# A change to a kernel

A Trainium2 kernel in raw Bass. Each change is traced through the code before it is run; then its result is given, and at the end why.

## The inputs

From the reference program:

~~~python
D_MODEL = 1024
BATCH = 1
SEQ = 512
DEPTH = 2
N_MIXERS = 2
N_HGRN_LAYERS = (DEPTH + 1) // 2
N_DSA_LAYERS = DEPTH // 2
HGRN_EXPAND = 128
HGRN_HEADS = D_MODEL // HGRN_EXPAND
HGRN_DK = HGRN_EXPAND
HGRN_DV = D_MODEL // HGRN_HEADS
HGRN_CHUNK = 32
ATT_HEADS = 16
ATT_HEAD_DIM = D_MODEL // ATT_HEADS
ATT_KV_HEADS = 2
ATT_GROUP = ATT_HEADS // ATT_KV_HEADS
IDX_HEADS = 8
IDX_HEAD_DIM = 64
TOPK_MAX = 256
Q_BLOCK = 128
DSA_SPLITS = (ATT_HEADS * ATT_HEAD_DIM, ATT_KV_HEADS * ATT_HEAD_DIM, ATT_KV_HEADS * ATT_HEAD_DIM,
              IDX_HEADS * IDX_HEAD_DIM, IDX_HEAD_DIM, IDX_HEADS)
DSA_IN_WIDTH = sum(DSA_SPLITS)
REL_BUCKETS = 32
REL_MAX_DIST = 128
D_FF = 2816
CONV_WIDTH = 3
EPS = 1e-6
NEG_BIG = -1e30
TINY = 1e-30
N_MIXERS_2 = 3
GRID_W = 64
N_HEADS = 16
HEAD_DIM = D_MODEL // N_HEADS
N_KV_HEADS = 4
ROPE_THETA = 10000.0
HY_ORDER = 2
HY_EMB_DIM = 33
HY_FILTER_WIDTH = 64
HY_FAST_DECAY = 0.3
HY_SLOW_DECAY = 1.5
HY_TARGET = 1e-2
S5_GROUP = 16
def setup_inputs(seed=0):
    out = dict(first_inputs(seed))
    for name, value in second_inputs(seed + 1).items():
        if name != "x":
            out[name + "_2"] = value
    return out
def setup_inputs(seed=0):
    import zlib
    import numpy as np
    out = dict(_drawn_inputs(seed))
    spreads = {}
    factors = {'rel_bias': 4.501,
     'ffn_conv_b': 3.834,
     'norm1_g_2': 4.652,
     'norm2_g_2': 6.547,
     'final_g_2': 2.957,
     'attn_q_gain_2': 8.0,
     'attn_k_gain_2': 8.0,
     'hy_conv_b_2': 4.749,
     'hy_f_b1_2': 4.105,
     'hy_f_b2_2': 3.017,
     'hy_f_freq_2': 8.0,
     'ffn_conv_b_2': 8.0}
    for name, (base, spread) in spreads.items():
        noise = np.random.default_rng([zlib.crc32(name.encode()), seed]).standard_normal(out[name].shape)
        drawn = base * np.exp(spread * noise) if base else spread * noise
        out[name] = __import__('jax').numpy.asarray(drawn.astype(out[name].dtype))
    for name, factor in factors.items():
        out[name] = (out[name] * factor).astype(out[name].dtype)
    return out
~~~

## The kernel

This version passes the check below. Parts that the changes do not touch are left out, as marked.

~~~python
import math
from contextlib import ExitStack
import numpy as np
import concourse.bass as bass
from concourse import mybir
F = mybir.dt.float32
R = mybir.dt.float32r
ALU = mybir.AluOpType
ACTF = mybir.ActivationFunctionType
AX_X = mybir.AxisListType.X
MUL, ADD, SUB = ALU.mult, ALU.add, ALU.subtract
L = 512
D = 1024
NT = D // 128
# ... lines 15 to 17 left out
EPS = 1e-6
# ... lines 19 to 24 left out
GROUPS = ((0, 4), (4, 8), (8, 11))
ACT_RING = 10
NE, NADA = 4, 7
STAT, OTHER, OB, HB = 7, 3, 3, 7
OBANK = 5
LEVEL_BANKS = (2, 4, 5, 6)
ORDER = [0, 1, 2, 3, None, 4, 5, 6, 7, 8]
LAG = 2
FFN_R = (2, 6, 11, 15)
# ... lines 34 to 40 stand in the diff
def second_bank(r, j):
    return 6 if j == 6 else 3 if NEXT[r][0].startswith("ffn") else 1
def logit_bank(u, e):
# ... lines 44 to 53 left out
ADA = {0: (0, 0, 6), 1: (0, 6, 6), 2: (1, 0, 12)}
# ... lines 55 to 62 left out
    at = 0
# ... lines 64 to 124 left out
    def then_inc(self, sem, by):
        return self
# ... lines 127 to 131 left out
    def wait_ge(self, sem, value):
        if self.e is not None and self.seen.get(sem, 0) < value:
            self.seen[sem] = value
            self.e.wait_ge(sem, value)
    @property
    def matmul(self):
        return self.e.matmul if self.e else nothing
# ... lines 139 to 142 left out
    def activation(self):
        return self.e.activation if self.e else nothing
# ... lines 145 to 151 left out
    def tensor_tensor(self):
        return self.e.tensor_tensor if self.e else nothing
    @property
    def tensor_scalar(self):
        return self.e.tensor_scalar if self.e else nothing
    @property
    def scalar_tensor_tensor(self):
        return self.e.scalar_tensor_tensor if self.e else nothing
# ... lines 160 to 166 left out
    def reciprocal(self):
        return self.e.reciprocal if self.e else nothing
# ... lines 169 to 187 left out
    def mark(self, name, *events, by=1):
        self.total[name] = self.total.get(name, 0) + by
        for event in events:
            self.value[event] = (name, self.total[name])
        self.newest[name.split("_")[0]] = (name, self.total[name])
        return (self.handles[name] if self.handles else None), by
    def end(self, engine, stage):
        self.value["end", stage, engine] = self.newest[engine]
    def at(self, *event):
        if self.counted is None:
            return None, 0
        name, value = self.counted[event]
        return self.handles[name], value
# ... lines 201 to 206 left out
        placed, at = [], 0
# ... lines 208 to 271 left out
def build(nc, A, out):
    ctx = ExitStack()
    with ctx:
        names = [0]
        def sb(shape, dt=F, stack=ctx):
            names[0] += 1
            return stack.enter_context(nc.sbuf_tensor(f"sb{names[0]}", list(shape), dt))
        banks8 = ctx.enter_context(nc.psum_tensor("ps", [128, 8, 512], F))
        ps = [banks8[:, b, :] for b in range(8)]
        FB = (4, 5, 6, 7)
        factor, factor_2 = banks8[:, 4:8, 0:128], banks8[:, 4:8, 128:256]
# ... lines 283 to 290 left out
        ident, ones = sb([128, 128]), sb([128, 128])
        quad = sb([128, 4, L])
        sq, ht = ([quad[:, 2 * i + n, :] for n in range(2)] for i in range(2))
        rb = [sb([128, L]) for _ in range(2)]
        eps, warm = sb([128, 1]), sb([128, 1])
# ... lines 296 to 301 left out
        g1c = sb([128, 8])
        lbt = sb([128, 4, 8])
        scratch = nc.dram_tensor("bias_by_distance", (16, 128, 640), F, kind="Internal")
# ... lines 305 to 307 left out
        with ExitStack() as st:
            H = Memory()
# ... lines 310 to 323 left out
        with ExitStack() as st:
            S = Memory()
# ... lines 326 to 367 left out
        def v(name, i=0, n=1):
            a, m = VEC[name]
            assert i + n <= m
            return vec[:, a + i:a + i + n]
# ... lines 372 to 387 left out
        Y.first = [t.rearrange("p (t c) -> p t c", t=4) for t in (Y.A4b[:, :], acc4[:, :], whf[fw["i"] % NW][:, 0:1024])]
# ... lines 389 to 400 left out
        def conv_weights(n):
            if n in (0, 1):
                wt = lambda tap, tile: v("cw0", 132 * n + 44 * tap + tile)
                bias = lambda tile: v("cb0", 44 * n + tile)
# ... lines 405 to 416 left out
        def alternate(t, n, first, second, step=1):
# ... lines 418 to 427 left out
        mark, at = signals.mark, signals.at
        def pe_program(pe):
            mark, at, end = signals.mark, signals.at, signals.end
            freed = [None] * 8
            def wait_bank(b):
                for event in freed[b] or ():
                    pe.wait_ge(*at(*event))
# ... lines 435 to 447 left out
            def project(sem, key, banks, done, then, tile=None, ready=None, rows=None, cols=(0, 1)):
                it = items[key]
                a, b = w_views(it)
                tile = tile or (lambda k: (hh[:, k, :], hl[:, k, :]))
                rows = rows or range(it["kt"])
                wait_weights(key)
                if rows[0] == 0:
                    for j in cols:
                        wait_bank(banks[j])
                for k in rows:
                    for event in ready(k):
                        pe.wait_ge(*at(*event))
                    for j in cols:
                        bk = banks[j]
                        c = slice(128 * j, 128 * j + 128)
                        last = k == it["kt"] - 1
                        m = product(ps[bk][:, :], [((a[:, k, c], b[:, k, c]), tile(k))], k == 0, last)
                        if last:
                            m.then_inc(*mark(sem, done[j], *([("used", key)] if j == 1 else [])))
                            freed[bk] = then[j]
            def project_half(key, j, half, bank, rows, ready, tile=None):
                it, hs = items[key], HALVES[half]
# ... lines 470 to 479 left out
            def project_tokens(key, c0, n, o, tt, ready):
                a, b = w_views(items[key])
                wait_weights(key)
                c = slice(128 * tt, 128 * tt + 128)
                for k in range(NT):
                    for event in ready(k):
# ... lines 486 to 494 stand in the diff
                pe.wait_ge(*at("inverse", *name))
                for tt in of:
                    p = slice(32 * tt, 32 * tt + 32)
                    wait_bank(FB[tt])
                    m = pe.matmul(ps[FB[tt]][:, to:to + 128], ones[p, :], rb[i][p, 0:128], start=True, stop=True, skip_group_check=True)
                m.then_inc(*mark("pe_stat", ("spread", *name)))
            def normalise(stage, i):
                spread(0, i, (stage,))
                for b in FB:
# ... lines 504 to 517 stand in the diff
                for j in range(2):
                    b = banks[1][j]
                    wait_bank(b)
                    project_half(key, j, 0, b, range(kt), ready, tile).then_inc(*mark(sem, ("res", r, 6 + j, 0)))
                    freed[b] = [("x", r, 6 + j, 0)]
# ... lines 523 to 536 left out
            def token_sums(squares, first, last, of):
                for tt in of:
                    m = pe.matmul(ps[STAT][:, tt:tt + 1], squares[:, 128 * tt:128 * tt + 128], ones[:, 0:1], start=first and tt == 0, stop=last,
                                  skip_group_check=True)
# ... lines 541 to 591 left out
            def halved_start(sem, r, keys, banks, done, then):
                stage, i = NEXT[r]
                ready = lambda half, k: [("h", stage, half, k, "hi"), ("h", stage, half, k, "lo")]
                for k in range(NT):
                    for n in range(2):
                        for j in range(2):
                            if k == 0:
                                wait_bank(banks[n][j])
                            project_half(keys[n], j, 0, banks[n][j], (k,), lambda k: ready(0, k))
                    if k == 2:
                        squared_half(r, 1)
                    elif k == 5:
                        spread_half(stage, i, 1)
                for n in range(2):
                    for k in range(NT):
                        for j in range(2):
                            m = project_half(keys[n], j, 1, banks[n][j], (k,), lambda k: ready(1, k))
# ... lines 609 to 623 stand in the diff
                        late()
                    names = [("res", r, 2 * n + i) for i in range(2)]
                    then = [[("x", r, 2 * n + i)] for i in range(2)]
                    if amid and n == 0:
                        rows, between = amid
                        project(sem, keys[n], banks[n % 2], names, then, tile=tile, ready=ready, rows=range(rows))
                        between()
                        project(sem, keys[n], banks[n % 2], names, then, tile=tile, ready=ready, rows=range(rows, NT))
                    elif n < len(begun):
                        project(sem, keys[n], banks[n % 2], names, then, tile=tile, ready=ready, rows=range(begun[n], NT))
# ... lines 634 to 637 left out
                    elif stats and n == 3:
                        project(sem, keys[n], banks[n % 2], names, then, tile=tile, ready=ready, cols=(0,))
                        squared(4)
                        squared(5)
                        project(sem, keys[n], banks[n % 2], names, then, tile=tile, ready=ready, cols=(1,))
# ... lines 643 to 807 left out
                    residual(sem, r0 + gi, [(stage, "down", gi, j) for j in range(4)], ((0, 1), (4, 5)),
                             lambda k: [("a", n, t0 + k, "hi"), ("a", n, t0 + k, "lo")],
                             tile=lambda k: (N.ah[:, (t0 + k) % ACT_RING, :], N.al[:, (t0 + k) % ACT_RING, :]),
                             stats=last, gain=n == 1, late=ada_last if last and n in ADA else None)
# ... lines 812 to 834 left out
            def attend(stage, logits, value, M, begun=0):
# ... lines 836 to 838 left out
                def turn(u):
                    keys = units[u][2]
                    for e in range(2):
                        b = turn_bank(u, e)
                        pe.wait_ge(*at("scaled", stage, u, e))
                        wait_bank(b)
                        for s in range(keys // 128):
                            c = slice(128 * s, 128 * s + 128)
                            m = pe.transpose(ps[b][:, c], M.P[2 * (u % 4) + e][:, c], ident[:, :])
                        m.then_inc(*mark(sem, ("turned", stage, u, e)))
                        freed[b] = [("pt", stage, u, e)]
                def values_of(u):
# ... lines 851 to 859 left out
                    for s in range(keys // 128):
                        for e in range(2):
                            m = pe.matmul(ps[OBANK][64 * e:64 * e + 64, q], value(j, s), M.PT[e][:, s, q], start=s == 0, stop=s == keys // 128 - 1,
                                          skip_group_check=True)
                    m.then_inc(*mark(sem, ("valued", stage, u), *([("value", stage, j)] if tt == 3 else [])))
                def values(j):
# ... lines 866 to 873 left out
                    for s in range(4):
                        q0 = 128 * s if stage == "dsa" else 0
                        for e in range(2):
                            m = pe.matmul(ps[OBANK][64 * e:64 * e + 64, q0:L], value(j, s), M.PT[e][:, s, q0:L], start=s == 0, stop=s == 3,
                                          skip_group_check=True)
# ... lines 879 to 894 left out
            def dsa():
# ... lines 896 to 951 left out
                    return m
                pe.wait_ge(*at("dv"))
# ... lines 954 to 965 stand in the diff
                def rotate_middle(n):
                    b1, b2 = ((4, 5), (6, 7))[n % 2]
# ... lines 968 to 970 left out
                    pe.wait_ge(*at("rot_sq", n))
# ... lines 972 to 977 left out
                    else:
                        pe.wait_ge(*at("pairs"))
                        for tt in range(4):
                            m = pe.matmul(ps[b1][:, 2 * tt:2 * tt + 2], sq[n % 2][:, 128 * tt:128 * tt + 128], T.pairs[:, :], start=True, stop=True,
                                          skip_group_check=True)
                    m.then_inc(*mark("pe_attn", ("rot_sum", n)))
# ... lines 984 to 986 left out
                    pe.matmul(ps[b2][:, :], T.perm[:, :], T.qg[n % 2][:, :], start=True, stop=True).then_inc(*mark("pe_attn", ("rot_perm", n)))
                    freed[b2] = [("rot_sin", n)]
                def rotate_end(n):
                    pe.wait_ge(*at("inverse", "rot", n))
# ... lines 991 to 997 left out
                    m.then_inc(*mark("pe_stat", ("spread", "rot", n)))
                def turn(new):
                    for n in waiting["end"]:
                        if n < 4:
                            rotate_end(n)
# ... lines 1003 to 1012 stand in the diff
                    if c0 == 0:
                        wait_bank(b)
                    m = project_tokens(("attn", "v"), 0, 256, ps[b][:, c0:c0 + 256], tt, ready)
                    if c0:
                        m.then_inc(*mark("pe_attn", ("av_mm", half), *([("used", ("attn", "v"))] if half else [])))
# ... lines 1018 to 1148 left out
            end("pe", "begin")
            normalise("hgrn", 0)
            hgrn()
# ... lines 1152 to 1158 stand in the diff
            ffn(3)
        def act_program(act):
            mark, at, end = signals.mark, signals.at, signals.end
# ... lines 1162 to 1175 left out
            def ahead(key):
                split(items[key]["i"] + NW)
            def rms(dst, bank, n, done, name):
                act.wait_ge(*at(*done))
                act.activation(dst, ps[bank][:, 0:dst.shape[1]], ACTF.Sqrt, bias=eps[:, 0:1], scale=1024.0 / n).then_inc(
                    *mark("act_stat", ("rms", *name)))
            def shifted(stage, shift, then=None):
                for j in range(NT):
                    t = ht[j % 2]
                    if shift is None:
                        act.wait_ge(*at("t", stage, j))
                        m = act.activation(hh[:, j, :], t[:, :], ACTF.Copy)
                    else:
                        act.wait_ge(*at("t", stage, j))
                        m = act.activation(hh[:, j, :], t[:, :], ACTF.Identity, bias=mod[:, shift + j:shift + j + 1])
                    m.then_inc(*mark("act_h", ("h", stage, j, "hi")))
                if then:
                    ahead(then)
# ... lines 1194 to 1199 stand in the diff
            def normalise(r, then, shift=None):
                stage, i = NEXT[r]
                rms_half(r, 0)
                squares_half(r, 6, 1)
                for half, hs in enumerate(HALVES):
                    for j in range(NT):
                        t, o = ht[j % 2][:, hs], hh[:, j, hs]
                        act.wait_ge(*at("t", stage, half, j))
                        if shift is None:
                            m = act.activation(o, t, ACTF.Copy)
                        else:
                            m = act.activation(o, t, ACTF.Identity, bias=mod[:, shift + j:shift + j + 1])
                        m.then_inc(*mark("act_h", ("h", stage, half, j, "hi"), *([("h", stage, j, "hi")] if half else [])))
                        if half == 0 and j == 1:
                            squares_half(r, 7, 1)
                        elif half == 0 and j == 4:
                            rms_half(r, 1)
                ahead(then)
# ... lines 1218 to 1225 stand in the diff
                for i in ((0, 1) if gain else (0,)):
                    g = v("final_norm", j) if i else 1.0
                    act.wait_ge(*at("x", r, j))
                    dst = (ht if i else sq)[1 if j in (0, 5, 7) else 0]
                    if j >= 6:
                        act.wait_ge(*at("sq_used", r, i, j - 2))
                    elif j == 5:
                        act.wait_ge(*at("sq_used", r, i, None))
                    elif j >= 2:
                        act.wait_ge(*at("acc", r, i, j - 1))
                    act.activation(dst[:, :], x[:, j, :], ACTF.Square, scale=g).then_inc(*mark("act_sq", ("sq", r, i, j)))
# ... lines 1237 to 1279 left out
            def hgrn():
# ... lines 1281 to 1315 left out
                def head_diagonal(h):
# ... lines 1317 to 1320 left out
                    for tt in range(4):
                        act.activation(rb[1][:, 128 * tt:128 * tt + 128], rb[0][:, 128 * (h % 2):128 * (h % 2) + 128], ACTF.Copy,
                                       scale=block_of[:, tt:tt + 1]).then_inc(*mark("act_stat", ("diagonal", h)))
# ... lines 1324 to 1327 left out
                def collect(h, n):
                    act.wait_ge(*at("scores", h, n))
                    if n < 7:
                        act.wait_ge(*at("collect", h, None))
                        bl = 1 << n
                        o, src = (t.rearrange("p (t q) -> p t q", t=4) for t in (H.S[h % 2][:, :], ps[level_bank(h, n)]))
# ... lines 1334 to 1465 left out
            def dsa(before):
                fence(before)
                def load_bias(j):
                    for h in (2 * j, 2 * j + 1):
                        src = bass.AP(tensor=scratch, offset=128 * 640 * h + 127, ap=[[639, 128], [1, 512]])
# ... lines 1471 to 1505 left out
                for c in range(4):
                    for i in range(2):
                        j, b = 2 * c + i, ((0, 1) if c % 2 else (2, 3))[i]
                        act.wait_ge(*at("dq_mm", j))
                        act.activation(S.q[:, j, :], ps[b][:, :], ACTF.Copy, scale=0.125).then_inc(*mark("act_dsa", ("dq", j)))
                    if c < 3:
                        ahead(("dsa", "q", c))
                def soften(u, e):
# ... lines 1514 to 1518 left out
                    act.activation(P, P, ACTF.Exp, bias=S.nm[:, c:c + 1], scale=1.0, accum_out=S.sm[:, c:c + 1]).then_inc(
                        *mark("act_dsa", ("exp", "dsa", u, e)))
                attend("dsa", S, soften)
# ... lines 1522 to 1533 stand in the diff
                def rotate(n, b, gain):
                    i = n % 2
                    act.wait_ge(*at("rot_mm", n))
                    if n >= 2:
                        act.wait_ge(*at("rot_t", n - 2))
                    act.activation(T.qg[i][:, :], ps[b][:, :], ACTF.Copy, scale=gain).then_inc(*mark("act_attn", ("rot_g", n)))
                    if n >= 2:
                        act.wait_ge(*at("rot_sum", n - 2))
                    act.activation(sq[i][:, :], ps[b][:, :], ACTF.Square).then_inc(*mark("act_attn", ("rot_sq", n)))
                def turn(new, banks, gain):
                    for n in waiting:
                        rms(rb[n % 2][:, 0:256] if n < 4 else T.rq[:, 8 * n - 32:8 * n - 24], ((4, 5), (6, 7))[n % 2][0], 64, ("rot_sum", n), ("rot", n))
                    waiting[:] = new
                    for i, n in enumerate(new):
                        rotate(n, banks[i], gain)
# ... lines 1549 to 1570 left out
            def hyena(before):
# ... lines 1572 to 1588 left out
                def tokens(i):
                    for half in range(2):
# ... lines 1591 to 1595 left out
                        src = ps[token_bank(i, half)][:, :].rearrange("p (t c) -> p t c", t=2)
# ... lines 1597 to 1657 left out
            normalise(1, ("hgrn", "out", 3))
            ffn(0, "hgrn")
            normalise(4, ("ffn0", "down", len(GROUPS) - 1, 3))
# ... lines 1661 to 1667 stand in the diff
            normalise(13, ("ffn2", "down", len(GROUPS) - 1, 3), 48)
            hyena("ffn2")
            normalise(14, ("hy", "out", 3), 72)
            ffn(3, "hy")
        def dve_program(dve):
# ... lines 1673 to 1676 left out
            def step(*name):
                return mark("dve_step", name)
# ... lines 1679 to 1685 left out
            def ahead(key):
                after = items[key]["i"] + NW
                if after < len(by_number) and not by_number[after]["special"]:
                    split_low(after)
# ... lines 1690 to 1692 left out
            def inverse(t, name):
                dve.wait_ge(*at("rms", *name))
                dve.reciprocal(t, t).then_inc(*mark("dve_stat", ("inverse", *name)))
            def blocks(t):
                return t.rearrange("p (t q) -> p t q", t=4)
            def shifted(stage, r, gain, shift, then=None, within=None):
                dve.wait_ge(*at("spread", stage))
                for j in range(NT + 1):
                    if j < NT:
                        dve.wait_ge(*at("x", r, j))
                        if j >= 2:
                            dve.wait_ge(*at("h", stage, j - 2, "lo"))
                        dve.scalar_tensor_tensor(blocks(ht[j % 2]), blocks(x[:, j, :]), gain(j), factor, MUL, MUL).then_inc(*mark("dve_h", ("t", stage, j)))
                    if j:
                        k = j - 1
                        dve.wait_ge(*at("h", stage, k, "hi"))
                        t, high = ht[k % 2], hh[:, k, :].bitcast(F)
                        if shift is None:
                            m = dve.tensor_tensor(hl[:, k, :], t[:, :], high, SUB)
                        else:
                            m = dve.scalar_tensor_tensor(hl[:, k, :], t[:, :], mod[:, shift + k:shift + k + 1], high, ADD, SUB)
                        m.then_inc(*mark("dve_h", ("h", stage, k, "lo")))
                        if k == 1 and within:
                            within()
                if then:
                    ahead(then)
            def normalise(stage, i, r, gain, shift=None, then=None, within=None):
                inverse(rb[i][:, 0:128], (stage,))
                shifted(stage, r, gain, shift, then, within)
            ended = {}
            def added(r, j, half):
                banks, scale = ended[r]
                hs, b = HALVES[half], banks[1 - half][j - 6] if r == LAST or half == 0 else second_bank(r, j)
                dve.wait_ge(*at("res", r, j, half))
                dve.wait_ge(*at("x", r - 1, j))
                if scale is None:
                    m = dve.tensor_tensor(x[:, j, hs], x[:, j, hs], ps[b][:, hs], ADD)
                else:
                    m = dve.scalar_tensor_tensor(x[:, j, hs], ps[b][:, hs], mod[:, scale + j:scale + j + 1], x[:, j, hs], MUL, ADD)
# ... lines 1732 to 1743 stand in the diff
                            if j >= 2:
                                dve.wait_ge(*at("h", stage, half, j - 2, "lo"))
                            dve.scalar_tensor_tensor(pieces(ht[j % 2][:, hs]), pieces(x[:, j, hs]), gain(j), own, MUL, MUL).then_inc(
                                *mark("dve_h", ("t", stage, half, j)))
                        if j:
# ... lines 1749 to 1751 left out
                            if shift is None:
                                m = dve.tensor_tensor(hl[:, k, hs], t, high, SUB)
                            else:
                                m = dve.scalar_tensor_tensor(hl[:, k, hs], t, mod[:, shift + k:shift + k + 1], high, ADD, SUB)
# ... lines 1756 to 1764 stand in the diff
                dve.tensor_scalar(g1c[:, :], mod[:, base + 8:base + 16], 1.0, None, ADD).then_inc(*step("g1", stage, 0))
                dve.wait_ge(*at("g1", stage, 0))
                dve.tensor_tensor(g1c[:, :], g1c[:, :], v(gain, 8 * layer, 8), MUL).then_inc(*step("g1", stage, 1))
                dve.wait_ge(*at("g1", stage, 1))
                normalise_halves(r, lambda j: g1c[:, j:j + 1], base, then)
            def accumulate(r, j, gain):
                for i in ((0, 1) if gain else (0,)):
                    one, total = ht if i else sq
                    dve.wait_ge(*at("sq", r, i, j))
                    if j > 1:
                        dve.wait_ge(*at("acc", r, i, j - 1))
                    dve.tensor_tensor(total[:, :], total[:, :], one[:, :], ADD).then_inc(*mark("dve_acc", ("acc", r, i, j)))
            def gained(j, hs, name):
                dve.wait_ge(*at("x", *((LAST, j) if len(name) == 2 else (LAST, *name[1:]))))
                dve.tensor_scalar(xg[:, j, hs], x[:, j, hs], v("final2", j), 32.0, MUL, MUL).then_inc(*mark("dve_x", name))
# ... lines 1780 to 1830 left out
                    dve.tensor_copy(x[:, j, :], ps[j % 4][:, :]).then_inc(*mark("dve_x", ("x", 0, j)))
# ... lines 1832 to 1923 left out
            def ffn(n, before):
# ... lines 1925 to 1927 left out
                scale = None if n < 2 else scale_of(stage)
                fence(before)
                def conv(cv, tile, b, dst, name):
                    dve.wait_ge(*at(name + "_0", n, tile))
                    found = taps(dst, ps[b], offset)
                    for k, (tap, o, i) in enumerate(found):
                        last = k == len(found) - 1
# ... lines 1935 to 1938 left out
                def ada_end(b):
                    layer, b0, blocks = ADA[n]
# ... lines 1941 to 1967 left out
                for gi, (p0, p1) in enumerate(GROUPS):
                    for p in range(p0, p1):
# ... lines 1970 to 1994 left out
                        if gi and p == p0:
                            residual(r0 + gi - 1, ((0, 1), (4, 5)), [(stage, "down", gi - 1, j) for j in range(4)], scale, stats=False)
                            ada(slot)
                            slot += 1
# ... lines 1999 to 2004 stand in the diff
                n, sem = len(units), f"dve_{stage}"
                def finish(j):
                    low(hl[:, j, :], ps[OBANK][:, :], hh[:, j, :], "dve_h", ("h", f"{stage}_o", j))
                for i in range(n + ALAG + 1):
# ... lines 2009 to 2011 left out
                    if 0 <= u < n:
# ... lines 2013 to 2015 left out
                        dve.reciprocal(M.rs[:, c], M.sm[:, c]).then_inc(*mark(sem, ("rs", stage, u)))
# ... lines 2017 to 2030 left out
            def dsa(before):
# ... lines 2032 to 2039 left out
                for tt in range(1, 4):
                    keys, o = 128 * (tt + 1), S.sel[tt]
                    for h in range(8):
                        dve.wait_ge(*at("relu", n))
                        src = S.relu[n % 2][:, 0:keys]
# ... lines 2045 to 2054 left out
                for tt in range(1, 4):
# ... lines 2056 to 2059 left out
                    for k in range(TOPK // 8):
                        dve.wait_ge(*at("left", tt, k))
                        dve.max(S.m8[:, :], o).then_inc(*step("eight", tt, k))
                        dve.wait_ge(*at("eight", tt, k))
                        dve.match_replace(o, S.m8[:, :], o, GONE).then_inc(*step("left", tt, k + 1))
                    dve.wait_ge(*at("left", tt, TOPK // 8))
                    dve.tensor_scalar(S.masked[tt], o, GONE, NEG, ALU.is_gt, MUL).then_inc(*mark("dve_dsa", ("sel", tt)))
                def soften(u):
# ... lines 2068 to 2070 left out
                    for e in range(2):
                        dve.wait_ge(*at("T", 2 * j + e))
                        dve.tensor_tensor_reduce(S.P[c + e][:, 0:keys], ps[logit_bank(u, e)][:, 0:keys],
                                                 S.T[(2 * j + e) % 4][:, 384 - 128 * tt:512], 1.0, -3e38, ADD, ALU.max, S.mx[:, c + e:c + e + 1]).then_inc(
                            *mark("dve_dsa", ("logits_read", "dsa", u, e)))
                    dve.wait_ge(*at("logits_read", "dsa", u, 1))
                    dve.tensor_scalar(S.nm[:, c:c + 2], S.mx[:, c:c + 2], -1.0, None, MUL).then_inc(*mark("dve_dsa", ("max", "dsa", u)))
# ... lines 2078 to 2106 stand in the diff
                def rotate_middle(n):
                    i = n % 2
                    b2 = ((4, 5), (6, 7))[i][1]
                    if n < 4:
                        inverse(rb[i][:, 0:256], ("rot", n))
                    else:
                        r, nr = (t[:, 8 * n - 32:8 * n - 24] for t in (T.rq, T.nrq))
                        inverse(r, ("rot", n))
                        dve.wait_ge(*at("inverse", "rot", n))
                        dve.tensor_scalar(nr, r, -4.0, None, MUL).then_inc(*step("minus", n))
# ... lines 2117 to 2131 left out
                def rotate_end(n):
# ... lines 2133 to 2136 left out
                    two = lambda t: t.rearrange("p (a q) -> p a q", a=2)
                    dve.tensor_tensor(two(T.kr[:, n, :]), two(T.t2[i][:, :]), wide, MUL).then_inc(*mark("dve_attn", ("rot", n)))
                def turn(new):
                    for n in waiting["end"]:
                        if n < 4:
                            rotate_end(n)
                    for n in waiting["middle"]:
                        rotate_middle(n)
                    waiting["end"], waiting["middle"] = waiting["middle"], new
# ... lines 2146 to 2229 left out
                    dve.tensor_tensor(dst[:, 0:2, :].rearrange("p a c -> p (a c)"), e[:, :], ps[bB][:, :], ADD).then_inc(*step(name, "sum", i, ft))
# ... lines 2231 to 2334 left out
            normalise_halves(1, lambda j: v("ffn_norm", j), None, ("hgrn", "out", 3))
            ffn(0, "hgrn")
            normalise_halves(4, lambda j: v("attn_norm", 8 + j), None, ("ffn0", "down", len(GROUPS) - 1, 3))
# ... lines 2338 to 2344 stand in the diff
            modulated(13, 1, "norm1", 0, ("ffn2", "down", len(GROUPS) - 1, 3))
            hyena("ffn2")
            modulated(14, 1, "norm2", 3, ("hy", "out", 3))
            ffn(3, "hy")
        def pool_program(pool):
# ... lines 2350 to 2353 left out
            def low(dst, src, high, sem, name):
                pool.wait_ge(*at(*name, "hi"))
                pool.tensor_tensor(dst, src, high.bitcast(F), SUB).then_inc(*mark(sem, (*name, "lo")))
            def low_weight(key):
                it = by_number[items[key]["i"] + NW]
                n, w = it["kt"] * it["n"], it["w"]
                pool.wait_ge(*at("hi", it["key"]))
                pool.tensor_tensor(wl[w][:, 0:n], raw[it["r"]][:, 0:n], wh[w][:, 0:n].bitcast(F), SUB).then_inc(*mark("pool_lo", ("lo", it["key"])))
# ... lines 2362 to 2385 left out
            def scale(stage, M):
# ... lines 2387 to 2392 left out
            def dsa():
                for key in ("kw",), ("kk",), ("v",), ("q", 0), ("q", 1), ("q", 2):
                    low_weight(("dsa", *key))
                scale("dsa", S)
# ... lines 2397 to 2402 stand in the diff
                fence(before)
                pool.wait_ge(*at("sine", 1))
# ... lines 2405 to 2419 left out
        def sp_program(sp):
# ... lines 2421 to 2454 left out
            for number_ in range(NRAW + NW, w0 + 6):
                weight(number_)
                first = 2 * (number_ - items["hgrn", "fq", 3]["i"])
# ... lines 2458 to 2562 left out
~~~

## The check

Each version is built for the chip and then run in the instruction-level simulator with its race detector on. The run must end, and the outputs must be finite and agree with the reference within bounds. A version can fail by a data race, a semaphore race, a deadlock, NaN or inf, wrong values, a read of memory that it has not written, or a refusal by the build. The simulator fills memory that was never written with NaN and refuses most reads of bytes that still belong to an earlier tile.

## Change 1, to the kernel above

~~~diff
--- before.py
+++ after.py
@@ -34,7 +34,8 @@
 UNITS = {"dsa": [(j, tt, 128 * (tt + 1)) for j in range(8) for tt in range(4)],
          "attn": [(j, tt, L) for j in range(8) for tt in range(4)]}
 ALAG = 3
-NEXT = {1: ("ffn0", 1), 4: ("dsa", 0), 5: ("ffn1", 1), 10: ("ffn2", 0), 13: ("hy", 1), 14: ("ffn3", 0)}
+NEXT = {1: ("ffn0", 1), 4: ("dsa", 0), 5: ("ffn1", 1), 8: ("attn", 1), 10: ("ffn2", 0), 13: ("hy", 1), 14: ("ffn3", 0)}
+TWICE, BOTH, FIRST = 8, (4, 6), (5, 7)
 HALVES = [slice(0, 256), slice(256, 512)]
 LAST, TURNED = 17, ((2, 3), (6, 4))
 BY_UNIT = {"dsa": False, "attn": True}
@@ -486,9 +487,9 @@
                         pe.wait_ge(*at(*event))
                     m = product(o, [((hh[:, k, c], hl[:, k, c]), (a[:, k, c0:c0 + n], b[:, k, c0:c0 + n]))], k == 0, k == NT - 1)
                 return m
-            def sums(bank, squares, first, last, of=range(4)):
+            def sums(bank, squares, first, last, of=range(4), c=0):
                 for tt in of:
-                    m = pe.matmul(ps[bank][32 * tt:32 * tt + 32, 0:128], ones[:, 0:32], squares[:, 128 * tt:128 * tt + 128],
+                    m = pe.matmul(ps[bank][32 * tt:32 * tt + 32, c:c + 128], ones[:, 0:32], squares[:, 128 * tt:128 * tt + 128],
                                   start=first, stop=last, skip_group_check=True)
                 return m
             def spread(to, i, name, of=range(4)):
@@ -504,14 +505,29 @@
                     freed[b] = [("t", stage, 7)]
             def spread_half(stage, i, half):
                 blocks = (2 * half, 2 * half + 1)
+                if stage == "attn":
+                    spread_pair(BOTH[half], rb[i], ("attn", half), blocks)
+                    freed[BOTH[half]] = [("t", stage, half, 7)]
+                    return
                 spread(0, i, (stage, half), blocks)
                 for tt in blocks:
                     freed[FB[tt]] = [("t", stage, half, 7)]
+            def spread_pair(bank, src, name, blocks):
+                pe.wait_ge(*at("inverse", *name))
+                wait_bank(bank)
+                for n, tt in enumerate(blocks):
+                    p = slice(32 * tt, 32 * tt + 32)
+                    if n:
+                        pe.wait_ge(*at("spread", *name, blocks[0]))
+                    pe.matmul(ps[bank][:, 128 * n:128 * n + 128], ones[p, :], src[p, 0:128], start=True, stop=True, skip_group_check=True).then_inc(
+                        *mark("pe_stat", ("spread", *name, tt)))
             def squared_half(r, half):
+                kinds = 2 if r == TWICE else 1
                 for j in (6, 7):
-                    pe.wait_ge(*at("sq", r, 0, j, half))
-                    sums(STAT, sq[j % 2], False, j == NT - 1, (2 * half, 2 * half + 1)).then_inc(
-                        *mark("pe_stat", ("sq_used", r, 0, j, half), *([("stat", r, half)] if j == NT - 1 else [])))
+                    for i in range(kinds):
+                        pe.wait_ge(*at("sq", r, i, j, half))
+                        sums(STAT, (sq, ht)[i][j % 2], False, j == NT - 1, (2 * half, 2 * half + 1), 128 * i).then_inc(
+                            *mark("pe_stat", ("sq_used", r, i, j, half), *([("stat", r, half)] if j == NT - 1 and i == kinds - 1 else [])))
             def halved_end(sem, r, key, banks, ready, tile, squared):
                 kt = items[key]["kt"]
                 stage, i = NEXT[r]
@@ -609,15 +625,21 @@
                             if k == NT - 1:
                                 m.then_inc(*mark(sem, done[n][j], *([("used", keys[n])] if j else [])))
                                 freed[banks[n][j]] = then[n][j]
+                    if r == TWICE and n == 0:
+                        freed[FIRST[1]] = [("rms", "final"), ("sum", 1)]
+                        for half in range(2):
+                            spread_pair(FIRST[half], rb[0], ("final",), (2 * half, 2 * half + 1))
+                            freed[FIRST[half]] = [("x", 9, 7)]
             def residual(sem, r, keys, banks, ready, tile=None, stats=True, gain=False, begun=(), amid=None, late=None):
                 def squared(j):
                     for i in ((0, 1) if gain else (0,)):
                         if j is None:
-                            wait_bank((STAT, OTHER)[i])
+                            if i == 0:
+                                wait_bank(STAT)
                             pe.wait_ge(*at("acc", r, i, 3))
                         else:
                             pe.wait_ge(*at("sq", r, i, j))
-                        sums((STAT, OTHER)[i], (ht if i else sq)[1 if j in (None, 5, 7) else 0], j is None, j == NT - 1).then_inc(
+                        sums(STAT, (ht if i else sq)[1 if j in (None, 5, 7) else 0], j is None and i == 0, j == NT - 1, c=128 * i).then_inc(
                             *mark("pe_stat", ("sq_used", r, i, j), *([("stat", r, i)] if j == NT - 1 else [])))
                 for n in range(4):
                     if late and n == 3:
@@ -954,12 +976,6 @@
                 done_of = attend("dsa", logits, lambda j, s: S.V[:, s, 64 * (j // 4):64 * (j // 4) + 64], S)
                 residual("pe_dsa", 5, [("dsa", "out", j) for j in range(4)], ((0, 1), (4, 5)), done_of, begun=(ALAG + 1,))
                 end("pe", "dsa")
-            def end_and_modulated():
-                freed[OTHER] = [("mean", "attn")]
-                spread(0, 1, ("attn",))
-                spread(128, 0, ("final",))
-                for b in FB:
-                    freed[b] = [("t", "attn", 7), ("x", 9, 7)]
             def attention():
                 ready = lambda k: [("h", "attn", k, "hi"), ("h", "attn", k, "lo")]
                 waiting = dict(middle=[], end=[])
@@ -1003,10 +1019,10 @@
                     for n in waiting["middle"]:
                         rotate_middle(n)
                     waiting["end"], waiting["middle"] = waiting["middle"], new
-                for g in range(2):
-                    project("pe_attn", ("attn", "kk", g), (0, 1) if g else (2, 3), [("rot_mm", 2 * g + i) for i in range(2)],
-                            [[("rot_sq", 2 * g + i)] for i in range(2)], ready=ready)
-                    turn([2 * g, 2 * g + 1])
+                halved_start("pe_attn", TWICE, [("attn", "kk", g) for g in range(2)], ((2, 3), (0, 1)),
+                             [[("rot_mm", 2 * g + i) for i in range(2)] for g in range(2)], [[[("rot_sq", 2 * g + i)] for i in range(2)] for g in range(2)])
+                turn([0, 1])
+                turn([2, 3])
                 for tt in range(4):
                     half, c0 = tt // 2, 256 * (tt % 2)
                     b = 2 + half
@@ -1152,7 +1168,6 @@
             ffn(0)
             dsa()
             ffn(1)
-            end_and_modulated()
             attention()
             ffn(2)
             hyena()
@@ -1194,6 +1209,12 @@
             def rms_half(r, half):
                 stage, i = NEXT[r]
                 p = slice(64 * half, 64 * half + 64)
+                if r == TWICE:
+                    act.wait_ge(*at("sum", half))
+                    act.activation(rb[i][p, 0:128], rb[i][p, 0:128], ACTF.Sqrt, scale=1024.0).then_inc(*mark("act_stat", ("rms", stage, half)))
+                    if half:
+                        rms(rb[0][:, 0:128], STAT, D, ("stat", r, 1), ("final",))
+                    return
                 act.wait_ge(*at("stat", r, half))
                 act.activation(rb[i][p, 0:128], ps[STAT][p, 0:128], ACTF.Sqrt, bias=eps[p, 0:1], scale=1024.0 / D).then_inc(
                     *mark("act_stat", ("rms", stage, half)))
@@ -1218,8 +1239,10 @@
             def squares_half(r, j, half):
                 hs = HALVES[half]
                 act.wait_ge(*at("x", r, j, half))
-                act.wait_ge(*at("sq_used", r, 0, j - 2))
-                act.activation(sq[j % 2][:, hs], x[:, j, hs], ACTF.Square).then_inc(*mark("act_sq", ("sq", r, 0, j, half)))
+                for i in range(2 if r == TWICE else 1):
+                    act.wait_ge(*at("sq_used", r, i, j - 2))
+                    act.activation((sq, ht)[i][j % 2][:, hs], x[:, j, hs], ACTF.Square, scale=v("final_norm", j) if i else 1.0).then_inc(
+                        *mark("act_sq", ("sq", r, i, j, half)))
             def squares(r, j, gain):
                 if j == 4:
                     act.activation(warm[:, :], eps[:, :], ACTF.Sqrt).then_inc(*mark("act_stat"))
@@ -1522,12 +1545,6 @@
                 ahead(("dsa", "q", 3))
                 residual(5, [("dsa", "out", j) for j in range(4)])
                 end("act", "dsa")
-            def end_and_modulated():
-                rms(rb[0][:, 0:128], STAT, D, ("stat", 8, 0), ("final",))
-                act.wait_ge(*at("mean", "attn"))
-                act.activation(rb[1][:, 0:128], rb[1][:, 0:128], ACTF.Sqrt, bias=eps[:, 0:1], scale=1024.0 * 1024.0 / D).then_inc(
-                    *mark("act_stat", ("rms", "attn")))
-                shifted("attn", 0, ("ffn1", "down", len(GROUPS) - 1, 3))
             def attention(before):
                 fence(before)
                 waiting = []
@@ -1661,7 +1678,7 @@
             dsa("ffn0")
             normalise(5, ("dsa", "out", 3))
             ffn(1, "dsa")
-            end_and_modulated()
+            normalise(TWICE, ("ffn1", "down", len(GROUPS) - 1, 3), 0)
             attention("ffn1")
             normalise(10, ("attn", "out", 3), 24)
             ffn(2, "attn")
@@ -1732,12 +1749,18 @@
                 m.then_inc(*mark("dve_x", ("x", r, j, half), *([("x", r, j)] if half else [])))
             def normalise_halves(r, gain, shift, then):
                 stage, i = NEXT[r]
+                if r == TWICE:
+                    both_norms(0)
                 inverse(rb[i][0:64, 0:128], (stage, 0))
                 added(r, 6, 1)
                 for half, hs in enumerate(HALVES):
                     own = banks8[:, FB[2 * half]:FB[2 * half] + 2, 0:128]
                     pieces = lambda t: t.rearrange("p (t q) -> p t q", t=2)
-                    dve.wait_ge(*at("spread", stage, half))
+                    if r == TWICE:
+                        own = pieces(ps[BOTH[half]][:, 0:256])
+                        dve.wait_ge(*at("spread", stage, half, 2 * half + 1))
+                    else:
+                        dve.wait_ge(*at("spread", stage, half))
                     for j in range(NT + 1):
                         if j < NT:
                             dve.wait_ge(*(at("x", r, j) if j < 6 else at("x", r, j, half)))
@@ -1756,9 +1779,14 @@
                             m.then_inc(*mark("dve_h", ("h", stage, half, k, "lo"), *([("h", stage, k, "lo")] if half else [])))
                             if half == 0 and k == 1:
                                 added(r, 7, 1)
-                            elif half == 0 and k == 4:
+                            elif half == 0 and k == 3 and r == TWICE:
+                                both_norms(1)
+                            elif half == 0 and k == (5 if r == TWICE else 4):
                                 inverse(rb[i][64:128, 0:128], (stage, 1))
-                ahead(then)
+                                if r == TWICE:
+                                    inverse(rb[0][:, 0:128], ("final",))
+                if then:
+                    ahead(then)
             def modulated(r, layer, gain, first, then):
                 stage, base = NEXT[r][0], 48 * layer + 8 * first
                 dve.wait_ge(*at("mod", 2 if layer else 1, ADA[2 if layer else 1][2] - 1))
@@ -1999,6 +2027,8 @@
                 gi = len(GROUPS) - 1
                 residual(r0 + gi, ((0, 1), (4, 5)), [(stage, "down", gi, j) for j in range(4)], scale, gain=n == 1,
                          late=ada_rest if n in ADA else None)
+                if n == 1:
+                    both_gains()
                 end("dve", stage)
             def attend(stage, M, soften, begun=0):
                 units = UNITS[stage]
@@ -2078,29 +2108,26 @@
                 attend("dsa", S, soften)
                 residual(5, ((0, 1), (4, 5)), [("dsa", "out", j) for j in range(4)])
                 end("dve", "dsa")
-            def end_and_modulated():
+            def both_gains():
                 dve.wait_ge(*at("mod", 0, ADA[0][2] - 1))
                 dve.tensor_scalar(g1c[:, :], mod[:, 8:16], 1.0, None, ADD).then_inc(*step("g1", "attn", 0))
                 dve.wait_ge(*at("g1", "attn", 0))
                 dve.tensor_tensor(g1c[:, :], g1c[:, :], v("norm1", 0, 8), MUL).then_inc(*step("g1", "attn", 1))
                 dve.wait_ge(*at("g1", "attn", 1))
                 dve.tensor_tensor(g1c[:, :], g1c[:, :], v("final_norm", 0, 8), MUL).then_inc(*step("g1", "attn", 2))
-                one, two = (rb[i][:, 0:128] for i in range(2))
-                inverse(one, ("final",))
-                dve.wait_ge(*at("inverse", "final"))
-                dve.wait_ge(*at("stat", 8, 1))
-                dve.tensor_tensor(two, one, ps[OTHER][:, 0:128], MUL).then_inc(*step("mean", "half"))
-                dve.wait_ge(*at("mean", "half"))
-                dve.tensor_tensor(two, two, one, MUL).then_inc(*mark("dve_stat", ("mean", "attn")))
-                dve.wait_ge(*at("rms", "attn"))
-                dve.reciprocal(two, two).then_inc(*step("second"))
-                dve.wait_ge(*at("second"))
-                dve.scalar_tensor_tensor(two, two, 32.0, one, MUL, MUL).then_inc(*mark("dve_stat", ("inverse", "attn")))
-                dve.wait_ge(*at("g1", "attn", 2))
-                dve.wait_ge(*at("spread", "final"))
-                shifted("attn", 8, lambda j: g1c[:, j:j + 1], 0, ("ffn1", "down", len(GROUPS) - 1, 3))
+            def both_norms(half):
+                p = slice(64 * half, 64 * half + 64)
+                t = rb[NEXT[TWICE][1]][p, 0:128]
+                dve.wait_ge(*at("stat", TWICE, half))
+                dve.tensor_scalar(t, ps[STAT][p, 0:128], EPS / D, EPS * EPS, MUL, ADD).then_inc(*step("sum_first", half))
+                dve.wait_ge(*at("sum_first", half))
+                dve.scalar_tensor_tensor(t, ps[STAT][p, 128:256], 1.0 / D, t, MUL, ADD).then_inc(*mark("dve_stat", ("sum", half)))
+            def first_norm():
+                dve.wait_ge(*at("spread", "final", 3))
+                own = banks8[:, FIRST[0]:FIRST[1] + 1:2, 0:256]
+                two = lambda t: t.rearrange("p (a q) -> p a q", a=2)
                 for j in range(NT):
-                    dve.scalar_tensor_tensor(blocks(x[:, j, :]), blocks(x[:, j, :]), v("final_norm", j), factor_2, MUL, MUL).then_inc(*mark("dve_x", ("x", 9, j)))
+                    dve.scalar_tensor_tensor(two(x[:, j, :]), two(x[:, j, :]), v("final_norm", j), own, MUL, MUL).then_inc(*mark("dve_x", ("x", 9, j)))
             def attention(before):
                 fence(before)
                 waiting = dict(middle=[], end=[])
@@ -2338,7 +2365,9 @@
             dsa("ffn0")
             normalise_halves(5, lambda j: v("ffn_norm", 8 + j), None, ("dsa", "out", 3))
             ffn(1, "dsa")
-            end_and_modulated()
+            dve.wait_ge(*at("g1", "attn", 2))
+            normalise_halves(TWICE, lambda j: g1c[:, j:j + 1], 0, None)
+            first_norm()
             attention("ffn1")
             modulated(10, 0, "norm2", 3, ("attn", "out", 3))
             ffn(2, "attn")
@@ -2397,6 +2426,7 @@
                 low_weight(("dsa", "q", 3))
                 end("pool", "dsa")
             def attention():
+                low_weight(("ffn1", "down", len(GROUPS) - 1, 3))
                 scale("attn", T)
                 end("pool", "attn")
             def hyena(before):
~~~

### Trace

1. Hunks in order.
 - `NEXT` gains `8: ("attn", 1)`; `TWICE, BOTH, FIRST = 8, (4, 6), (5, 7)`.
 - `sums` gains column offset `c`.
 - `spread_half` branches for "attn" to a new `spread_pair` (bank 4 or 6, rb[1]). `squared_half` runs two kinds into STAT (bank 7), columns 0:128 and 128:256.
 - `halved_start` adds the "final" spreads into banks 5 and 7. `residual.squared` moves kind 1 from bank 3 to bank 7.
 - `end_and_modulated` goes from three engines. kk 0 and kk 1 are projected by `halved_start` in banks (2,3),(0,1).
 - ACT: `rms_half` and `squares_half` get TWICE branches. DVE: `both_norms`, `both_gains`, `first_norm`, and `then=None`. Pool: one `low_weight`.

2. Accumulation in bank 7. At j None, kind 0 starts with `first` true on quadrants 0..3, which clears their bits over the whole bank. Kind 1 follows with start false at columns 128:256. Does it add to stale data? The Trainium skill's PSUM page says a matmul without the flag overwrites where the bit is clear, and PE matmuls stay in program order. `j is None and i == 0` gives that order. Later blocks (4, 5, halves of 6 and 7) all have start false and add. The sums are sound.

3. Arithmetic. Let S0 = sum x², S1 = sum (xg)², a = S0/D + eps. The product of both inverse roots is 1/sqrt(S1/D + eps·a). `EPS / D, EPS * EPS` gives eps·S0/D + eps², and `1.0 / D` adds S1/D, which is that same expression. `Sqrt, scale=1024.0` gives 32·root; the spread sums 32 equal rows and cancels the 32. The removed chain had `32.0 * one` times the second inverse, the same scale. g1c still holds (1+mod)·norm1·final_norm. The values match.

4. Half 0 handshake. PE marks `("stat", 8, 0)` at j=7, i=1, after kind 0. DVE `both_norms(0)` waits for it, reads partitions 0:64, and marks `("sum", 0)`. ACT waits on that, then marks `("rms","attn",0)`; DVE `inverse` follows, then `added(r, 6, 1)`. PE `spread_pair(4, rb[1], ("attn",0), (0,1))` marks `("spread","attn",0,0)` and `(...,1)`; DVE waits for `2 * half + 1` = 1. The names agree. The call of `spread_half` for half 0 is left out.

5. Do two row tiles hit one bank together? tt=0 and tt=1 use rows 0:32 and 32:64, both into bank 4. The line `pe.wait_ge(*at("spread", *name, blocks[0]))` makes the second wait for completion of the first. The half 1 pair (rows 64, 96 in bank 6) and the final pairs do the same. That is the separation the PSUM page demands of row tiles.

6. Deadlock walk. PE `halved_start` k=0 waits on bank 1, freed by `("x",8,7,1)`, since `second_bank(8,7)` is 1. DVE does `added(r,7,1)` at k=1 and needs only an earlier `res`. PE k=2 runs `squared_half(8,1)`: it needs sq 6 and 7 of half 1; ACT issues 7 after j=1 and waits on that same x. DVE k=3 runs `both_norms(1)`, needing `stat(8,1)`, which PE reaches after h lo 2, already issued. ACT after j=4 waits `("sum",1)`; hi 4 needs t4, which DVE issued before lo 3 and `both_norms(1)`. DVE at k=5 needs lo 5, hence hi 5, which ACT issues after both rms instructions; then both inverses. PE after k=5 spreads half 1, and DVE half 1 waits for spread 3. No cycle appears.

7. Weights for that interleave. kk 1 is needed at k=0, while ACT's `ahead(then)` comes after both halves. If NW were 2, kk 1 would be split only then, and the loop would close on itself. NW is left out. `halved_start` always takes two keys beside such an `ahead`, so the printed structure implies that at least two items past `down 3` are ready; the definition is not shown, so this stays a residual doubt.

8. Who splits the low part that DVE used to split? `then=None` drops it on DVE, and `low_weight(("ffn1","down",...,3))` on Pool writes the same item, `i + NW`, after `("hi", key)`. The high part is written by ACT into the same slot, so the slot's release is inherited from ACT's split; the body of `split` is left out. The event is `("lo", key)`, marked once. Pool reads and writes SBUF only.

9. ht used as squares and as t. DVE writes ht[0][:, 0:256] for t0 only after spread 0, which follows stat 0 and PE's reads of columns 0:256. Half 1 squares are in columns 256:512, and DVE writes those after spread 1, which follows stat 1. ACT's overwrites wait `("sq_used", r, i, j - 2)`, with 6→4 and 7→5 for both kinds. Indices j%2 agree with `1 if j in (0,5,7)`.

10. Bank 7: statistics, then factors. The final spread writes columns 0:256 after `freed[7] = [("rms","final"), ("sum",1)]`, so both DVE and ACT reads are over. ACT's full read of bank 7 for `("final",)` follows its own wait on sum 1, so it cannot collide with DVE. During `both_norms(0)` PE may write only quadrants 2 and 3 while DVE reads 0 and 1; different quadrants do not collide. Bank 5 is reached through `wait_bank`, and its last recorded release is `("x",8,7,0)`.

11. `first_norm` overwrites x. Its wait, spread final 3, follows rms final, stat 1 and thus ACT's last square of x. DVE's own t reads are covered by the same wait: PE issues the final spreads only after its waits for `("h","attn",1,k)`, whose lo parts DVE marks behind those reads. `banks8[:, 5:8:2, 0:256]` is [128, 2, 256], matching `two(x[:, j, :])`, and block order 0,1 | 2,3 is right. One PSUM operand per instruction is kept, also in `both_norms`.

12. After that: `rotate_middle(0)` takes banks 4 and 5, released by t attn 0 7 and x 9 7; n=1 takes 6 and 7, by t attn 1 7 and x 9 7. kk banks release on rot_sq as before, and rot_mm 0..3 keep banks (2,3),(0,1). v uses full `("h","attn",k,...)`, marked in half 1. rb[0] is rewritten by rotation only after rot_sum, behind PE's spreads.

13. g1c: step 2 is waited for before normalising. Mod is complete by the wait in `both_gains`, and ACT's bias read follows t. `end("dve","ffn1")` now falls on the last gain step, queued behind the first halves of the residual's tiles 6 and 7; their second halves come after it, but they touch only x and PSUM.

14. Weighing: no fault was found in the printed lines. The riskiest new access is the final spread into bank 7 over the statistics, closed by `freed[FIRST[1]] = [("rms", "final"), ("sum", 1)]`. The unseen NW and halved tail leave some doubt of a deadlock. The forecast is a pass.

Verdict before the run: it passes the check (chance of passing: 82 in 100).

### Result

The version passed the check. It also gave the right result on a Trainium2 chip.

## Why change 1 passed

A near version failed with a data race:

~~~text
PsumBankConflict: PSUM bank conflict (core 0): PE WRITE(ps) and the earlier PE WRITE(ps) both use PSUM bank 4, partitions 0-31, and nothing orders them: the earlier instruction is PE instruction #6434 and engine PE is only synchronized with PE instructions through #6418. PSUM collision: two Tensor Engine matmuls from different row tiles (stationary operands at SBUF partitions 0 and 32, tiling mode 32x128) write the same PSUM bank quadrant (partitions 0-127 and 0-127) without ordering. The PE array runs different row tiles of one tiling mode concurrently; on trn2 this is NRT error 1004 (PSUM_COLLISION) at 4 or more fp32 columns per matmul and silently wrong sums at 1-2 columns.
[cut]
~~~

From that version to this one:

~~~diff
--- before.py
+++ after.py
@@ -518,6 +518,8 @@
                 for n, tt in enumerate(blocks):
                     p = slice(32 * tt, 32 * tt + 32)
-                    m = pe.matmul(ps[bank][:, 128 * n:128 * n + 128], ones[p, :], src[p, 0:128], start=True, stop=True, skip_group_check=True)
-                m.then_inc(*mark("pe_stat", ("spread", *name, blocks[0])))
+                    if n:
+                        pe.wait_ge(*at("spread", *name, blocks[0]))
+                    pe.matmul(ps[bank][:, 128 * n:128 * n + 128], ones[p, :], src[p, 0:128], start=True, stop=True, skip_group_check=True).then_inc(
+                        *mark("pe_stat", ("spread", *name, tt)))
             def squared_half(r, half):
                 kinds = 2 if r == TWICE else 1
@@ -1757,5 +1759,5 @@
                     if r == TWICE:
                         own = pieces(ps[BOTH[half]][:, 0:256])
-                        dve.wait_ge(*at("spread", stage, half, 2 * half))
+                        dve.wait_ge(*at("spread", stage, half, 2 * half + 1))
                     else:
                         dve.wait_ge(*at("spread", stage, half))
@@ -2122,6 +2124,5 @@
                 dve.scalar_tensor_tensor(t, ps[STAT][p, 128:256], 1.0 / D, t, MUL, ADD).then_inc(*mark("dve_stat", ("sum", half)))
             def first_norm():
-                dve.wait_ge(*at("spread", "final", 2))
-                dve.wait_ge(*at("spread", "final", 0))
+                dve.wait_ge(*at("spread", "final", 3))
                 own = banks8[:, FIRST[0]:FIRST[1] + 1:2, 0:256]
                 two = lambda t: t.rearrange("p (a q) -> p a q", a=2)
~~~

The change puts the spreads of two token blocks into one PSUM bank: `spread_pair` writes columns `128 * n` of bank 4, 6, 5 or 7. The blocks use `ones[p, :]` at partitions 32·tt, so the two matmuls come from different row tiles, yet both cover all 128 output partitions. The old code gave each block its own bank of `FB`.

The PSUM page decides it: different row tiles may not write one bank and quadrant at once, and software must order them. Starting in program order on PE is not enough.

`pe.wait_ge(*at("spread", *name, blocks[0]))` before the second matmul keeps it right, because every matmul now increments `pe_stat` under its own `tt`.

The near version had neither the wait nor a mark on the first matmul. Its message names bank 4 and stationary operands at partitions 0 and 32, with PE synchronised only through #6418 while the earlier write is #6434. That fits the pair tt=0 and tt=1 of `("attn", 0)`, which uses `BOTH[0]` = 4.

The new names also move the consumers: DVE waits for `2 * half + 1` and for `("spread", "final", 3)`, each the last matmul of its series. Disjoint columns did not save the pair in the near version, since the conflict goes by bank and quadrant.

The trace in hindsight. The forecast was right. Step 5 decided it: it names the row tiles at rows 0:32 and 32:64 in bank 4 and closes them with the added wait, which is exactly what the near version lacked. Its extension to the pairs in banks 6, 5 and 7 also holds. Step 7 rested on the left-out NW and on an inference about other uses of `halved_start`; step 8 rested on the left-out body of `split`; step 4 noted an unseen call of `spread_half`. The pass settles that none of these deadlocks or races in the check, and the chip run gave right values.

To carry over. When matmuls of one tiling mode whose stationary operands start at different 32-partition rows are moved into one PSUM bank and quadrant, check that a wait for the completion of the one before, or an explicit drain, stands between them. Check too that the consumer waits for the last of them.
